# A change to a kernel

A Trainium2 kernel in Tile for eight cores. Each change is traced through the code before it is run; then its result is given, and at the end why.

## The inputs

From the reference program:

~~~python
D_MODEL = 2048
BATCH = 1
SEQ = 1024
DEPTH = 1
D_MIX = D_MODEL
SB_HEADS = 8
SB_HEAD_DIM = 128
SB_WIDTH = SB_HEADS * SB_HEAD_DIM
DF_HEADS = 8
DF_QK_DIM = 64
DF_V_DIM = 2 * DF_QK_DIM
DF_WIDTH = DF_HEADS * DF_V_DIM
ROPE_DIM = DF_QK_DIM // 4
ROPE_THETA = 500000.0
PLE_DIM = 256
Q_BLOCK = 128
NORM_EPS = 1e-6
SUBLN_EPS = 1e-5
LAMBDA_STD = 0.1
IN_SIZES = (SB_WIDTH, SB_WIDTH, SB_WIDTH, SB_WIDTH,
            DF_HEADS * 2 * DF_QK_DIM, DF_HEADS * 2 * DF_QK_DIM,
            DF_WIDTH, DF_WIDTH)
IN_COLS = sum(IN_SIZES)
kernel_name = "hybrid_stickbreak_diffattn_ple"
_drawn_inputs = setup_float32
def setup_float32(seed: int = 0) -> dict:
    key = jax.random.key(0)
    ks = jax.random.split(key, 16)
    f32 = jnp.float32
    nrm = lambda k, shape, scale: jax.random.normal(k, shape, f32) * scale
    return {
        "x": nrm(ks[0], (BATCH, SEQ, D_MODEL), 1.0),
        "p": nrm(ks[1], (DEPTH, BATCH, SEQ, PLE_DIM), 1.0),
        "norm_mix_g": 1.0 + nrm(ks[2], (DEPTH, D_MODEL), 0.02),
        "w_in": nrm(ks[3], (DEPTH, D_MODEL, IN_COLS), D_MODEL ** -0.5),
        "lambda_q1": nrm(ks[4], (DEPTH, DF_QK_DIM), LAMBDA_STD),
        "lambda_k1": nrm(ks[5], (DEPTH, DF_QK_DIM), LAMBDA_STD),
        "lambda_q2": nrm(ks[6], (DEPTH, DF_QK_DIM), LAMBDA_STD),
        "lambda_k2": nrm(ks[7], (DEPTH, DF_QK_DIM), LAMBDA_STD),
        "subln_g": 1.0 + nrm(ks[8], (DEPTH, DF_V_DIM), 0.02),
        "w_out": nrm(ks[9], (DEPTH, D_MIX, D_MODEL), D_MIX ** -0.5),
        "norm_ple_g": 1.0 + nrm(ks[10], (DEPTH, D_MODEL), 0.02),
        "w_ple_gate": nrm(ks[11], (DEPTH, D_MODEL, D_MODEL), D_MODEL ** -0.5),
        "w_ple_proj": nrm(ks[12], (DEPTH, PLE_DIM, D_MODEL), PLE_DIM ** -0.5),
        "norm_final_g": 1.0 + nrm(ks[13], (D_MODEL,), 0.02),
    }
def setup_float32(seed=0):
    import zlib
    import numpy as np
    out = dict(_drawn_inputs(seed))
    spreads = {}
    factors = {'norm_mix_g': 3.93,
     'lambda_k1': 6.312,
     'lambda_q2': 6.707,
     'subln_g': 69.371,
     'norm_ple_g': 200.0,
     'norm_final_g': 21.283,
     'p': 3.172,
     'w_ple_gate': 4.517,
     'w_ple_proj': 3.175}
    for name, (base, spread) in spreads.items():
        noise = np.random.default_rng([zlib.crc32(name.encode()), seed]).standard_normal(out[name].shape)
        drawn = base * np.exp(spread * noise) if base else spread * noise
        out[name] = __import__('jax').numpy.asarray(drawn.astype(out[name].dtype))
    for name, factor in factors.items():
        out[name] = (out[name] * factor).astype(out[name].dtype)
    return out
def setup_inputs():
    return {k: jnp.asarray(v).astype(jnp.bfloat16) for k, v in setup_float32(0).items()}
~~~

## The kernel

This version passes the check below.

~~~python
import ml_dtypes
import numpy as np
import concourse.bass as bass
from concourse.libnrt import PhysicalAddress, get_dma_mask_from_physical, logical_to_physical_core_id
from concourse import mybir
F32 = mybir.dt.float32
BF16 = mybir.dt.bfloat16
F16 = mybir.dt.float16
AF = mybir.ActivationFunctionType
OP = mybir.AluOpType
AX = mybir.AxisListType
S = 1024
D = 2048
NT = 8
KB = 16
SB_SCALE = 128 ** -0.5
DF_SCALE = 0.125
LAMBDA_INIT = 0.8 - 0.6
GROUPS = [list(range(8))]
def input_shard_spec():
    return {}
def _chip(arm):
    node = arm.node_id_4
    first = arm.logical - arm.logical % 8
    taken, to = 0, []
    phys = [logical_to_physical_core_id(first + r, node, trn_type="TRN2") for r in range(8)]
    free = {r: get_dma_mask_from_physical(arm.pa.phys, ph) for r, ph in enumerate(phys)}
    masks = {}
    for r in sorted(range(8), key=lambda r: bin(free[r]).count("1")):
        mine = [e for e in range(16) if (free[r] & ~taken) >> e & 1][:2]
        masks[r] = sum(1 << e for e in mine)
        taken |= masks[r]
    for r in range(8):
        to.append((PhysicalAddress.from_phys(phys[r], node_id=node), masks[r]))
    return arm.logical % 8, to
def _to_first(arm):
    node = arm.node_id_4
    ph = logical_to_physical_core_id(arm.logical - arm.logical % 8, node, trn_type="TRN2")
    return PhysicalAddress.from_phys(ph, node_id=node), get_dma_mask_from_physical(arm.pa.phys, ph)
def _rope_tables():
    inv = (500000.0 ** (-np.arange(0, 16, 2, dtype=np.float32) / 16.0)).astype(np.float32)
    ang = (np.arange(S, dtype=np.float32)[:, None] * inv[None, :]).astype(np.float32)
    c, s = np.cos(ang).T, np.sin(ang).T
    cos = np.ones((128, S), np.float32)
    sin = np.zeros((128, S), np.float32)
    rot = np.zeros((128, 128), np.float32)
    for base in (0, 64):
        cos[base:base + 8] = c
        cos[base + 8:base + 16] = c
        sin[base:base + 8] = s
        sin[base + 8:base + 16] = s
        for i in range(8):
            rot[base + 8 + i, base + i] = -1.0
            rot[base + i, base + 8 + i] = 1.0
    return cos, sin, rot
def kernel(tc, ins, outs):
    nc = tc.nc
    x, p, w_in = ins["x"], ins["p"], ins["w_in"]
    out = outs[0]
    pid = nc.sync.partition_id()
    cos_np, sin_np, rot_np = _rope_tables()
    cos_d = nc.inline_tensor(cos_np.astype(np.float16), name="rope_cos")
    sin_d = nc.inline_tensor(sin_np.astype(np.float16), name="rope_sin")
    rot_d = nc.inline_tensor(rot_np.astype(np.float16), name="rope_rot")
    eye_d = nc.inline_tensor(np.eye(128, dtype=np.float32), name="eye_tab")
    tri_np = np.where(np.arange(128)[None, :] <= np.arange(128)[:, None], 0.0, -1e30).astype(np.float32)
    fold_np = (np.arange(128)[None, :] % 32 == np.arange(128)[:, None] % 32).astype(np.float32)
    fold_d = nc.inline_tensor(fold_np, name="fold_tab")
    low_np = np.where(np.arange(128)[None, :] < np.arange(128)[:, None], 0.0, -1e30).astype(np.float32)
    low_d = nc.inline_tensor(low_np.astype(ml_dtypes.bfloat16), name="low_tab")
    tri_d = nc.inline_tensor(tri_np.astype(ml_dtypes.bfloat16), name="tri_tab")
    from contextlib import ExitStack
    with ExitStack() as st:
        big = st.enter_context(tc.tile_pool(name="big", bufs=1))
        con = st.enter_context(tc.tile_pool(name="con", bufs=1))
        tmp = st.enter_context(tc.tile_pool(name="tmp", bufs=2))
        sml = st.enter_context(tc.tile_pool(name="sml", bufs=4))
        psm = st.enter_context(tc.tile_pool(name="psm", bufs=2, space=bass.MemoryType.PSUM))
        K = 1024
        xT = [big.tile([128, S], BF16, name=f"xT{k}", tag=f"xT{k}", offset=k * 2 * K) for k in range(KB)]
        o = 32 * K
        wseg = {}
        for nm in ("sbk", "sbq", "dfk", "dfq", "sbg", "dfg"):
            wseg[nm] = big.tile([128, KB, 128], BF16, name="w" + nm, tag="w" + nm, offset=o)
            o += 4 * K
        wv = big.tile([128, KB, 256], BF16, name="wv", tag="wv", offset=o)
        o = 64 * K
        wo = [None] * KB
        for k in range(8):
            wo[k] = big.tile([128, D], BF16, name=f"wo{k}", tag=f"wo{k}", offset=o)
            o += 4 * K
        od = o
        xr = [big.tile([128, 2, S], BF16, name=f"xr{j}", tag=f"xr{j}", offset=od + (j % 4) * 4 * K) for j in range(8)]
        acc_a = big.tile([128, S], F32, name="acc_a", tag="acc_a", offset=od + 16 * K)
        acc_b = big.tile([128, S], F32, name="acc_b", tag="acc_b", offset=od + 20 * K)
        accb = big.tile([128, S], BF16, name="accb", tag="accb", offset=od + 24 * K)
        aoff = {}
        cur = 128 * K
        def at(nm, shape, dt, nbytes):
            nonlocal cur
            t = big.tile(shape, dt, name=nm, tag=nm, offset=cur)
            aoff[nm] = cur
            cur += nbytes
            return t
        def small(ap, shape, nm, dt=BF16, eng=None):
            t = con.tile(shape, dt, name=nm, tag=nm)
            (eng or nc.sync).dma_start(out=t[:], in_=ap)
            return t
        SEG = dict(sbq=0, sbk=1, sbv=2, sbg=3, dfq=4, dfk=5, dfv=6, dfg=7)
        w_r = w_in[0].rearrange("(kb p) n -> p kb n", p=128)
        def wsl(nm):
            return w_r[:, :, bass.ds(pid * 128 + SEG[nm] * 1024, 128)]
        gm_b = small(ins["norm_mix_g"][0].rearrange("(kb p) -> p kb", p=128), [128, KB], "gm_b", eng=nc.scalar)
        eye_f = small(eye_d[:, :], [128, 128], "eye_f", F32, nc.scalar)
        lam_t = con.tile([128, 4, 64], BF16, name="lam_t")
        for n, nm in enumerate(("lambda_q1", "lambda_k1", "lambda_q2", "lambda_k2")):
            nc.scalar.dma_start(out=lam_t[:, n, :], in_=ins[nm][:, :].to_broadcast([128, 64]))
        sub_b = small(ins["subln_g"][0].rearrange("(p o) -> p o", o=1), [128, 1], "sub_b", eng=nc.scalar)
        def wslice(nm, k0, n):
            nc.sync.dma_start(out=wseg[nm][:, k0:k0 + n, :], in_=wsl(nm)[:, k0:k0 + n, :])
        for j in range(8):
            if j % 2 == 0:
                wslice("sbk", 2 * j, 4)
                if j:
                    wslice("sbq", 2 * j, 4)
            nc.sync.dma_start_transpose(out=xr[j][:], in_=x[0, :, j * 256:(j + 1) * 256])
            if j == 0:
                wslice("sbq", 0, 4)
            if j % 2 == 1:
                wslice("dfk", 2 * j - 2, 4)
        cosT = big.tile([128, S], F16, name="cosT", tag="cosT", offset=od)
        sinT = big.tile([128, S], F16, name="sinT", tag="sinT", offset=od + 4 * K)
        wple = big.tile([128, 2, D], BF16, name="wple", tag="wple", offset=od + 24 * K)
        eye_b = con.tile([128, 128], BF16, name="eye_b")
        nc.vector.tensor_copy(eye_b[:], eye_f[:])
        eye_h = big.tile([128, 128], F16, name="eye_h", tag="eye_h", offset=od + 2 * K)
        gm = con.tile([128, KB], F32, name="gm")
        nc.vector.tensor_copy(gm[:], gm_b[:])
        ones = con.tile([128, 128], BF16, name="ones")
        nc.vector.memset(ones[:], 1.0)
        rstd = con.tile([128, NT], F32, name="rstd")
        qT = at("qT", [128, S], BF16, 2 * K)
        kT = at("kT", [128, S], BF16, 2 * K)
        rstd_bc = at("rstd_bc", [128, S], F32, 4 * K)
        sil_s = at("sil_s", [128, S], BF16, 2 * K)
        qz = [at(f"qz{c}", [128, S], F16, 2 * K) for c in range(2)]
        kd = at("kd", [128, S], F16, 2 * K)
        sil_d = at("sil_d", [128, S], BF16, 2 * K)
        v_sb = [at(f"v{t}", [128, 256], BF16, 512) for t in range(NT)]
        rec = [at(f"rec{n}", [128, 8, 2, 32], BF16, K) for n in range(2)]
        mix = at("mix", [128, 32, 2, 32], BF16, 4 * K)
        def part(i, n, sd):
            return mix[:, 4 * i:4 * i + 4 * n, sd, :]
        def split(ap):
            return ap.rearrange("p (r c) -> p r c", c=32)
        rec += [con.tile([128, 8, 2, 32], BF16, name=f"rec{n}") for n in (2, 3)]
        mhalf = con.tile([128, 1], F32, name="mhalf")
        nc.vector.memset(mhalf[:], -0.5)
        def rsqrt_pool(dst, ssum, n, eps):
            v = sml.tile([128, 1], F32, name="v", tag="v")
            nc.gpsimd.tensor_scalar(out=v[:], in0=ssum, scalar1=1.0 / n, scalar2=eps, op0=OP.mult, op1=OP.add)
            nc.gpsimd.tensor_tensor(out=dst, in0=v[:], in1=mhalf[:], op=OP.pow)
        def startup():
            kps = psm.tile([128, S], F32, name="kps", tag="s")
            qps = psm.tile([128, S], F32, name="qps", tag="s")
            dps = [psm.tile([128, 512], F32, name="dps", tag="p") for h in range(2)]
            sqs, adds = [], []
            def early(kb):
                for h in range(2):
                    nc.tensor.matmul(dps[h][:], wseg["dfk"][:, kb, :], xT[kb][:, h * 512:h * 512 + 512],
                                     start=(kb == 0), stop=(kb == KB - 1))
            for kb in range(KB):
                raw = xr[kb // 2][:, kb % 2, :]
                nc.vector.tensor_scalar(out=xT[kb][:], in0=raw, scalar1=gm[:, kb:kb + 1], scalar2=None, op0=OP.mult)
                if kb < 2:
                    nc.scalar.activation((acc_b if kb else acc_a)[:], raw, AF.Square)
                else:
                    sq = tmp.tile([128, S], BF16, name="sq", tag="w2", bufs=4)
                    nc.scalar.activation(sq[:], raw, AF.Square)
                    if kb < 12:
                        adds.append((nc.gpsimd, acc_b, sq) if kb in (3, 5, 7, 9) else (nc.vector, acc_a, sq))
                    else:
                        sqs.append(sq)
                if len(adds) > 1 or (kb > 11 and adds):
                    e, acc, sq = adds.pop(0)
                    e.tensor_tensor(out=acc[:], in0=acc[:], in1=sq[:], op=OP.add)
                if kb == 13:
                    nc.vector.tensor_tensor(out=accb[:], in0=acc_a[:], in1=acc_b[:], op=OP.add)
                    sqs.append(accb)
                for nm, ps in (("sbk", kps), ("sbq", qps)):
                    for h in range(2):
                        sl = slice(h * 512, (h + 1) * 512)
                        nc.tensor.matmul(ps[:, sl], wseg[nm][:, kb, :], xT[kb][:, sl], start=(kb == 0), stop=(kb == KB - 1))
                if kb > 3:
                    early(kb - 4)
            nc.gpsimd.tensor_copy(eye_h[:], eye_f[:])
            nc.sync.dma_start(out=cosT[:], in_=cos_d[:, :])
            nc.sync.dma_start(out=sinT[:], in_=sin_d[:, :])
            nc.sync.dma_start(out=wv[:, :, 0:128], in_=wsl("sbv"))
            nc.sync.dma_start(out=wv[:, :, 128:256], in_=wsl("dfv"))
            nc.sync.dma_start(out=wseg["dfq"][:], in_=wsl("dfq"))
            rc_ps = avb[:, 0, 0:NT]
            for t in range(NT):
                for n, sq in enumerate(sqs):
                    nc.tensor.matmul(rc_ps[:, t:t + 1], sq[:, t * 128:(t + 1) * 128], ones[:, 0:1],
                                     start=(n == 0), stop=(n == len(sqs) - 1))
            nc.vector.tensor_scalar(out=rstd[:], in0=rc_ps[:], scalar1=1.0 / D, scalar2=1e-6, op0=OP.mult, op1=OP.add)
            nc.gpsimd.tensor_tensor(out=rstd[:], in0=rstd[:], in1=mhalf[:].to_broadcast([128, NT]), op=OP.pow)
            for kb in range(12, 16):
                early(kb)
            ready.append(1)
            def wide(h):
                rp = psm.tile([128, 4, 128], F32, name="rp", tag="t", bufs=1) if h == 0 else avb
                for t in range(4):
                    nc.tensor.matmul(rp[:, t, :], rstd[:, h * 4 + t:h * 4 + t + 1].to_broadcast([128, 128]),
                                     eye_f[:], start=True, stop=True)
                nc.scalar.activation(rstd_bc[:, h * 512:h * 512 + 512], rp[:].rearrange("p a b -> p (a b)"), AF.Copy)
            def narrow(h):
                sl = slice(h * 512, h * 512 + 512)
                for ps, dst in ((kps, kT), (qps, qT)):
                    nc.vector.tensor_tensor(out=dst[:, sl], in0=ps[:, sl], in1=rstd_bc[:, sl], op=OP.mult)
            wide(0)
            wide(1)
            parts = [rope("dfk", h, dps[h], first=h == 0) for h in range(2)]
            parts[0][0]()
            parts[1][0]()
            narrow(0)
            parts[0][1]()
            fill(4.2)
            narrow(1)
            parts[0][2]()
            parts[1][1]()
            fill(2.0)
            parts[1][2]()
            fill(0.6)
        avb = psm.tile([128, 4, 128], F32, name="avb", tag="av", bufs=1)
        turns = [0, 0]
        def slot(half):
            turns[half] ^= 1
            return avb[:, 2 * half + turns[half], :]
        def load_wo(*ks):
            for k in ks:
                wo[k] = big.tile([128, D], BF16, name=f"wo{k}", tag=f"wo{k}", offset=od + (k - 8) * 4 * K)
                nc.sync.dma_start(out=wo[k][:], in_=ins["w_out"][0, k * 128:(k + 1) * 128, :])
        wg = [None] * KB
        def load_wg(*ks):
            for k in ks:
                wg[k] = big.tile([128, D], BF16, name=f"wg{k}", tag=f"wg{k}", offset=(k * 4 + 32) % 64 * K)
                nc.sync.dma_start(out=wg[k][:], in_=ins["w_ple_gate"][0, k * 128:(k + 1) * 128, :])
        later, held, ready = [], [], []
        def release():
            while held:
                held.pop(0)()
        def group(nm, h):
            ps = psm.tile([128, 512], F32, name="ps", tag="p")
            for kb in range(KB):
                nc.tensor.matmul(ps[:], wseg[nm][:, kb, :], xT[kb][:, h * 512:(h + 1) * 512],
                                 start=(kb == 0), stop=(kb == KB - 1))
                yield 0.263
            return ps
        def proj_gate(nm, h, dst):
            ps = yield from group(nm, h)
            sl = slice(h * 512, (h + 1) * 512)
            gs = tmp.tile([128, 512], F32, name="gs", tag="gs", bufs=2)
            nc.vector.scalar_tensor_tensor(out=gs[:], in0=ps[:], scalar=0.5, in1=rstd_bc[:, sl], op0=OP.mult, op1=OP.mult)
            sg = tmp.tile([128, 512], F32, name="sg", tag="gs", bufs=2)
            nc.scalar.activation(sg[:], gs[:], AF.Tanh)
            nc.vector.scalar_tensor_tensor(out=dst[:, sl], in0=sg[:], scalar=1.0, in1=gs[:], op0=OP.add, op1=OP.mult)
        def proj_v(t):
            ps = psm.tile([128, 256], F32, name="pv", tag="p")
            for kb in range(KB):
                nc.tensor.matmul(ps[:], xT[kb][:, t * 128:(t + 1) * 128], wv[:, kb, :],
                                 start=(kb == 0), stop=(kb == KB - 1))
                yield 0.131
            held.append(lambda: nc.scalar.activation(v_sb[t][:], ps[:], AF.Copy, scale=rstd[:, t:t + 1]))
            if ready:
                release()
        def rope(nm, h, ps, first=False):
            sl = slice(h * 512, (h + 1) * 512)
            if first:
                q0 = big.tile([128, 512], F16, name="q0f", tag="q0f", offset=od + 3 * K)
            else:
                q0 = tmp.tile([128, 512], F16, name="q0", tag="q0", bufs=1)
            sc = DF_SCALE if nm == "dfq" else 1.0
            qc = big.tile([128, 512], F16, name="qc", tag="qc", offset=od + 6 * K)
            qs = big.tile([128, 512], F16, name="qs", tag="qs", offset=od + 7 * K)
            def scaled():
                nc.vector.scalar_tensor_tensor(out=q0[:], in0=ps[:], scalar=sc, in1=rstd_bc[:, sl], op0=OP.mult, op1=OP.mult)
            def turn():
                nc.vector.tensor_tensor(out=qc[:], in0=q0[:], in1=cosT[:, sl], op=OP.mult)
                nc.vector.tensor_tensor(out=qs[:], in0=q0[:], in1=sinT[:, sl], op=OP.mult)
            def tail():
                pr = psm.tile([128, 512], F32, name="pr", tag="p")
                nc.tensor.matmul(pr[:], eye_h[:], qc[:], start=True, stop=False)
                nc.tensor.matmul(pr[:], rot_b[:], qs[:], start=False, stop=True)
                if nm == "dfq":
                    for c in range(2):
                        r = slice(c * 64, c * 64 + 64)
                        nc.scalar.activation(qz[c][r, sl], pr[r, :], AF.Copy)
                    if h == 1:
                        load_wo(8, 9)
                else:
                    nc.scalar.activation(kd[:, sl], pr[:], AF.Copy)
            return scaled, turn, tail
        def proj_rope(nm, h):
            ps = yield from group(nm, h)
            scaled, turn, tail = rope(nm, h, ps)
            scaled()
            turn()
            later.append([2.0, tail])
        ple = [con.tile([128, 512], BF16, name=f"ple{st_}") for st_ in range(4)]
        def embed():
            ptp = psm.tile([128, 2, 4, 32], BF16, name="ptp", tag="t", bufs=1)
            for k in range(2):
                for st_ in range(4):
                    nc.tensor.transpose(ptp[:, k, st_, :], p_s[:, st_, k * 128:(k + 1) * 128], eye_b[0:32, 0:32])
            pT = con.tile([128, 2, 4, 32], BF16, name="pT")
            nc.scalar.activation(pT[:], ptp[:], AF.Copy)
            def rest(st_):
                pq = psm.tile([128, 512], F32, name="pq", tag="p")
                for k in range(2):
                    for g in range(4):
                        nc.tensor.matmul(pq[g * 32:g * 32 + 32, :], pT[:, k, st_, :], wple[:, k, g * 512:g * 512 + 512],
                                         start=(k == 0), stop=(k == 1))
                nc.scalar.activation(ple[st_][:], pq[:], AF.Copy, scale=0.5)
                if st_ == 3:
                    load_wo(14, 15)
            for st_ in range(4):
                later.append([(3.1, 5.4, 7.0, 9.0)[st_], lambda st_=st_: rest(st_)])
            yield 0.2
        def out_proj(st_, acc):
            for n, k in enumerate((0, 1, 2, 3, 4, 5, 6, 7, 10, 11, 12, 13, 14, 15, 8, 9)):
                for g in range(4):
                    nc.tensor.matmul(acc[g * 32:g * 32 + 32, :], rec[st_][:, k % 8, k // 8, :], wo[k][:, g * 512:g * 512 + 512],
                                     start=(n == 0), stop=(n == KB - 1))
                yield 0.263
        def gate(st_, acc, hT):
            for n, k in enumerate(GORD):
                for g in range(4):
                    nc.tensor.matmul(acc[g * 32:g * 32 + 32, :], hT[:, k % 4, k // 4, :], wg[k][:, g * 512:g * 512 + 512],
                                     start=(n == 0), stop=(n == KB - 1))
                yield 0.263
        def row_rsqrt(st_, s2, half):
            tot = avb[:, 2 + st_ % 2, 0:1]
            m = 1.0 / (half * half)
            nc.tensor.matmul(tot, fold[:], s2[:], start=True, stop=True)
            v = sml.tile([128, 1], F32, name="vr", tag="v")
            nc.vector.tensor_scalar(out=v[:], in0=tot, scalar1=m / D, scalar2=m * 1e-6, op0=OP.mult, op1=OP.add)
            r = sml.tile([128, 1], F32, name="rr_", tag="rown")
            nc.gpsimd.tensor_tensor(out=r[:], in0=v[:], in1=mhalf[:], op=OP.pow)
            return r
        def finish(st_, wait):
            for _ in range(wait):
                yield
            acc = psm.tile([128, 512], F32, name="oacc", tag="p")
            streams.append((f"o{st_}", out_proj(st_, acc)))
            while f"o{st_}" not in done:
                yield
            if st_ < 2:
                hh = con.tile([128, 512], F32, name=f"hh{st_}")
            else:
                hh = big.tile([128, 512], F32, name=f"hh{st_}", tag=f"hh{st_}", offset=aoff["qT" if st_ == 2 else "kT"])
            hg = tmp.tile([128, 512], BF16, name="hg", tag="w2", bufs=4)
            jk = tmp.tile([128, 512], BF16, name="jkh", tag="rb", bufs=1)
            s2 = sml.tile([128, 1], F32, name="s2h", tag="s2")
            nc.vector.tensor_tensor(out=hh[:], in0=acc[:], in1=xl[:, st_, :], op=OP.add)
            nc.vector.tensor_tensor(out=hg[:], in0=hh[:], in1=gple[:], op=OP.mult)
            nc.scalar.activation(jk[:], hh[:], AF.Square, accum_out=s2[:])
            yield
            yield
            yield
            tp = psm.tile([128, 4, 128], BF16, name="htp", tag="t", bufs=1)
            for j in range(4):
                nc.tensor.transpose(tp[:, j, :], hg[:, j * 128:j * 128 + 128], eye_b[:])
            hT = con.tile([128, 4, 4, 32], BF16, name=f"hT{st_ % 2}", tag=f"hT{st_ % 2}")
            nc.scalar.activation(hT[:].rearrange("p j g c -> p j (g c)"), tp[:], AF.Copy)
            r = row_rsqrt(st_, s2, 0.5)
            yield
            acc = psm.tile([128, 512], F32, name="gacc", tag="p")
            streams.append((f"g{st_}", gate(st_, acc, hT)))
            while f"g{st_}" not in done:
                yield
            jk = tmp.tile([128, 512], BF16, name="jkf", tag="rb", bufs=1)
            s2 = sml.tile([128, 1], F32, name="s2f", tag="s2")
            th = tmp.tile([128, 512], F32, name="th", tag="gs", bufs=2)
            h2g = tmp.tile([128, 512], F32, name="h2g", tag="gs", bufs=2)
            nc.scalar.activation(th[:], acc[:], AF.Tanh, scale=r[:])
            nc.vector.scalar_tensor_tensor(out=th[:], in0=th[:], scalar=1.0, in1=ple[st_][:], op0=OP.add, op1=OP.mult)
            nc.vector.tensor_tensor(out=hh[:], in0=hh[:], in1=th[:], op=OP.add)
            nc.scalar.activation(jk[:], hh[:], AF.Square, accum_out=s2[:])
            nc.vector.tensor_tensor(out=h2g[:], in0=hh[:], in1=gfin[:], op=OP.mult)
            yield
            yield
            yield
            yield
            r = row_rsqrt(st_, s2, 1.0)
            yield
            res = xl[:, st_, :]
            nc.vector.tensor_scalar(out=res[:, 0:256], in0=h2g[:, 0:256], scalar1=r[:], scalar2=None, op0=OP.mult)
            nc.scalar.activation(res[:, 256:512], h2g[:, 256:512], AF.Copy, scale=r[:])
            if st_ == 1:
                while not sent:
                    yield
                gather(0, 2, xl[:, 0:2, :].rearrange("p a b -> p (a b)"), aoff["sil_s"])
            elif st_ > 1:
                gather(st_, 1, res, (64 if st_ == 2 else 72) * K)
        def gather(st_, cnt, mine, off):
            every = big.tile([128, 8, cnt * 512], BF16, name=f"every{st_}", tag=f"every{st_}", offset=off)
            def write(h, r0, r1, src):
                for g in range(4):
                    rows = out[0, (st_ + h) * 256:(st_ + h) * 256 + 256, g * 512:g * 512 + 512].rearrange("(r t) c -> t r c", r=8)
                    nc.sync.dma_start(out=rows[:, r0:r1, :], in_=src(slice(g * 32, g * 32 + 32), slice(h * 512, h * 512 + 512)))
            with tc.collective(replica_groups=GROUPS, shared_outs=[every[:]], sems=1, alternate_barrier_sems=True) as cc:
                for arm in tc.SwitchCoreId([mybir.EngineType.Pool, mybir.EngineType.SP], n=256):
                    me = arm.logical % 8
                    if me:
                        pa, mask = _to_first(arm)
                        cc.remote_dma(every[:, me, :], mine, remote_sem=cc.sems[0], pid=pa.pnc, routing_id=pa.rid,
                                      dma_engine_mask=mask)
                    else:
                        cc.wait_entry_barrier(synchronizes=[every[:]])
                        n = 0
                        for r in range(1, 8):
                            ph = logical_to_physical_core_id(arm.logical + r, arm.node_id_4, trn_type="TRN2")
                            n += bin(get_dma_mask_from_physical(ph, arm.pa.phys)).count("1")
                        for h in range(cnt):
                            write(h, 0, 1, lambda ps, cs: mine[ps, cs].rearrange("p (o c) -> p o c", o=1))
                        cc.wait_inc(cc.sems[0], n, acquire=[every[:]])
                        for h in range(cnt):
                            write(h, 1, 8, lambda ps, cs: every[ps, 1:8, cs])
        streams = [(f"v{t}", proj_v(t)) for t in range(4)] + [("dfq0", proj_rope("dfq", 0)), ("embed", embed())]
        streams += [("sbg0", proj_gate("sbg", 0, sil_s)), ("dfg0", proj_gate("dfg", 0, sil_d))]
        streams += [("v4", proj_v(4)), ("v5", proj_v(5)), ("dfq1", proj_rope("dfq", 1)), ("sbg1", proj_gate("sbg", 1, sil_s))]
        streams += [("v6", proj_v(6)), ("v7", proj_v(7)), ("dfg1", proj_gate("dfg", 1, sil_d))]
        done = set()
        freed = dict(dfq1=(3,), v7=(6, 7), sbg1=(4,), dfg1=(5, 8, 9, 10, 11, 12, 13, 14, 15))
        def step():
            nm, g = streams[0]
            try:
                cost = next(g)
            except StopIteration:
                streams.pop(0)
                done.add(nm)
                if nm in freed:
                    load_wg(*freed[nm])
                return 0.0
            if ready:
                for e in later:
                    e[0] -= cost
            for e in [e for e in later if e[0] <= 0]:
                later.remove(e)
                e[1]()
            return cost
        debt = [0.0]
        def fill(us):
            debt[0] = max(debt[0], -0.8) + us
            while debt[0] > 0 and streams:
                debt[0] -= step()
        def need(*names):
            for nm in names:
                while nm not in done:
                    debt[0] -= step()
        def flush():
            if any(e[1].__name__ == "tail" for e in later):
                fill(2.0)
            for e in [e for e in later if e[1].__name__ == "tail"]:
                later.remove(e)
                e[1]()
        def sb_a(i):
            W = (i + 1) * 128
            z = psm.tile([128, S], F32, name="z", tag="s")
            for c0 in range(0, W, 512):
                c1 = min(W, c0 + 512)
                last = c1 == W
                nc.tensor.matmul(z[:, c0:c1], qT[:, i * 128:(i + 1) * 128], kT[:, c0:c1], start=True, stop=not last)
                if last:
                    nc.tensor.matmul(z[:, i * 128:W], eye_b[:], low_b[:], start=False, stop=True)
            nb = tmp.tile([128, S], F32, name="nb", tag="f4")
            nc.scalar.activation(nb[:, 0:W], z[:, 0:W], AF.Tanh, scale=-0.5 * SB_SCALE)
            nc.scalar.activation(nb[:, 0:W], nb[:, 0:W], AF.Copy, scale=0.5, bias=0.5)
            yield
            P = tmp.tile([128, S + 8], F32, name="P", tag="P", bufs=1)
            nc.vector.memset(P[:, W:W + 1], 1.0)
            nc.vector.tensor_tensor_scan(out=P[:, 0:W][:, ::-1], data0=nb[:, 0:W][:, ::-1],
                                         data1=zero[:, 0:1].to_broadcast([128, W]), initial=1.0, op0=OP.mult, op1=OP.add)
            w = tmp.tile([128, S], BF16, name="w", tag="w2", bufs=4)
            nc.vector.tensor_tensor(out=w[:, 0:W], in0=P[:, 1:W + 1], in1=P[:, 0:W], op=OP.subtract)
            yield
            tp = psm.tile([128, S], BF16, name="tp", tag="t", bufs=1)
            for j in range(i + 1):
                nc.tensor.transpose(tp[:, j * 128:(j + 1) * 128], w[:, j * 128:(j + 1) * 128], eye_b[:])
            wT = tmp.tile([128, S], BF16, name="wT", tag="w2", bufs=4)
            nc.scalar.activation(wT[:, 0:W], tp[:, 0:W], AF.Copy)
            need(f"v{i}")
            yield
            av = slot(0)
            for j in range(i + 1):
                nc.tensor.matmul(av[:], v_sb[j][:, 0:128], wT[:, j * 128:(j + 1) * 128], start=(j == 0), stop=(j == i))
            nc.scalar.activation(part(i, 1, 0), split(av), AF.Copy)
            yield
            yield
            yield
        def mixing(h):
            sl = slice(h * 256, (h + 1) * 256)
            o0 = h % 2 * 256
            nc.vector.tensor_tensor(out=part(2 * h, 2, 0), in0=part(2 * h, 2, 0), in1=split(sil_s[:, sl]), op=OP.mult)
            tq = psm.tile([128, 256], BF16, name="tq", tag="t", bufs=1)
            for j in range(2):
                nc.tensor.transpose(tq[:, j * 128:(j + 1) * 128], on_all[:, o0 + j * 128:o0 + j * 128 + 128], eye_b[:])
            nc.vector.scalar_tensor_tensor(out=part(2 * h, 2, 1), in0=split(tq[:]), scalar=gsub[:, 0:1], in1=split(sil_d[:, sl]),
                                           op0=OP.mult, op1=OP.mult)
        def df_a(i):
            need("dfq0", *(("dfq1",) if i > 3 else ()))
            flush()
            W = (i + 1) * 128
            pp = tmp.tile([128, 2, S], BF16, name="pp", tag="f4")
            sm = sml.tile([128, 2], F32, name="sm", tag="sm")
            nm = sml.tile([128, 2], F32, name="nm", tag="nm")
            for c in range(2):
                s = psm.tile([128, S], F32, name="s", tag="s")
                for c0 in range(0, W, 512):
                    c1 = min(W, c0 + 512)
                    last = c1 == W
                    nc.tensor.matmul(s[:, c0:c1], qz[c][:, i * 128:(i + 1) * 128], kd[:, c0:c1], start=True, stop=not last)
                    if last:
                        nc.tensor.matmul(s[:, i * 128:W], eye_b[:], tri_b[:], start=False, stop=True)
                nc.vector.tensor_reduce(out=nm[:, c:c + 1], in_=s[:, 0:W], axis=AX.X, op=OP.max, negate=True)
                nc.scalar.activation(pp[:, c, 0:W], s[:, 0:W], AF.Exp, bias=nm[:, c:c + 1], accum_out=sm[:, c:c + 1])
                if c == 0:
                    fill(0.4)
            yield
            rc = sml.tile([128, 2], F32, name="rc", tag="rc")
            nc.vector.reciprocal(rc[:], sm[:])
            rr = sml.tile([128, 1], F32, name="rr", tag="rr")
            nc.vector.scalar_tensor_tensor(out=rr[:], in0=sm[:, 0:1], scalar=nlam[:, 0:1], in1=rc[:, 1:2], op0=OP.mult, op1=OP.mult)
            a = tmp.tile([128, S], BF16, name="a", tag="w2", bufs=4)
            nc.vector.scalar_tensor_tensor(out=a[:, 0:W], in0=pp[:, 1, 0:W], scalar=rr[:, 0:1], in1=pp[:, 0, 0:W], op0=OP.mult, op1=OP.add)
            yield
            tp = psm.tile([128, S], BF16, name="tp", tag="t", bufs=1)
            for j in range(i + 1):
                nc.tensor.transpose(tp[:, j * 128:(j + 1) * 128], a[:, j * 128:(j + 1) * 128], eye_b[:])
            aT = tmp.tile([128, S], BF16, name="aT", tag="w2", bufs=4)
            nc.scalar.activation(aT[:, 0:W], tp[:, 0:W], AF.Copy)
            need(f"v{i}")
            yield
            av = slot(0)
            for j in range(i + 1):
                nc.tensor.matmul(av[:], aT[:, j * 128:(j + 1) * 128], v_sb[j][:, 128:256], start=(j == 0), stop=(j == i))
            ss = sml.tile([128, 1], F32, name="ss2", tag="ss")
            jk = tmp.tile([128, 128], F32, name="jk", tag="rb", bufs=1)
            nc.scalar.activation(jk[:], av[:], AF.Square, scale=rc[:, 0:1], accum_out=ss[:])
            r2 = sml.tile([128, 1], F32, name="r2", tag="r2")
            rsqrt_pool(r2[:], ss[:], 128, 1e-5)
            nc.gpsimd.tensor_tensor(out=r2[:], in0=r2[:], in1=rc[:, 0:1], op=OP.mult)
            yield
            nc.scalar.activation(on_all[:, (i % 4) * 128:(i % 4) * 128 + 128], av[:], AF.Copy, scale=r2[:])
            yield
            yield
        on_all = con.tile([128, 512], BF16, name="on_all")
        zero = con.tile([128, 1], F32, name="zero")
        nc.gpsimd.memset(zero[:], 0.0)
        for c in range(2):
            nc.gpsimd.memset(qz[c][:], 0.0)
        rot_b = small(rot_d[:, :], [128, 128], "rot_b", F16)
        tri_b = small(tri_d[:, :], [128, 128], "tri_b")
        low_b = small(low_d[:, :], [128, 128], "low_b")
        fold = small(fold_d[:, :], [128, 128], "fold", F32)
        def a2a(st_):
            dst = rec[st_]
            with tc.collective(replica_groups=GROUPS, shared_outs=[dst[:]], sems=1, alternate_barrier_sems=True) as cc:
                for arm in tc.SwitchCoreId([mybir.EngineType.Pool], n=256):
                    me, to = _chip(arm)
                    cc.remote_dma_fused([
                        bass.RemoteDMATransfer(
                            dma_engine_mask=mask, srcs=[mix[:, st_ * 8 + r, :, :]],
                            dsts=[bass.Dst(dst[:, me, :, :], rid=pa.rid, pnc=pa.pnc, write_sem=cc.sems[0].sem)])
                        for r, (pa, mask) in enumerate(to)])
                cc.wait_inc(cc.sems[0], 16, acquire=[dst[:]])
        GORD = (0, 1, 2, 3, 6, 7, 4, 5, 8, 9, 10, 11, 12, 13, 14, 15)
        manual = tc.manual_schedule(engines={mybir.EngineType.PE, mybir.EngineType.Activation, mybir.EngineType.DVE})
        manual.__enter__()
        startup()
        for nm in ("sbg", "dfg"):
            nc.sync.dma_start(out=wseg[nm][:], in_=wsl(nm))
        p_s = con.tile([32, 4, 256], BF16, name="p_s")
        nc.sync.dma_start(out=p_s[:], in_=p[0, 0].rearrange("(s q) c -> q s c", s=4)[bass.ds(pid * 32, 32), :, :])
        xl = con.tile([128, 4, 512], BF16, name="xl")
        nc.sync.dma_start(out=wple[:], in_=ins["w_ple_proj"][0].rearrange("(kb p) n -> p kb n", p=128))
        for k in range(8):
            nc.sync.dma_start(out=wo[k][:], in_=ins["w_out"][0, k * 128:(k + 1) * 128, :])
        gple = con.tile([128, 512], BF16, name="gple")
        gfin = con.tile([128, 512], BF16, name="gfin")
        for g in range(4):
            rs, cs = slice(g * 32, g * 32 + 32), slice(g * 512, (g + 1) * 512)
            nc.sync.dma_start(out=xl[rs, :, :], in_=x[0].rearrange("(s q) c -> q s c", s=4)[bass.ds(pid * 32, 32), :, cs])
            nc.sync.dma_start(out=gple[rs, :], in_=ins["norm_ple_g"][:, cs].to_broadcast([32, 512]))
            nc.sync.dma_start(out=gfin[rs, :], in_=ins["norm_final_g"][cs].rearrange("(o d) -> o d", o=1).to_broadcast([32, 512]))
        load_wo(12, 13, 10, 11)
        load_wg(0, 1, 2)
        gsub = con.tile([128, 1], F32, name="gsub")
        nc.vector.tensor_scalar(out=gsub[:], in0=sub_b[:], scalar1=1.0 - LAMBDA_INIT, scalar2=None, op0=OP.mult)
        def scalars():
            nlam = con.tile([128, 1], F32, name="nlam")
            d12 = con.tile([128, 2], F32, name="d12")
            jl = tmp.tile([128, 64], F32, name="jl", tag="rb", bufs=1)
            for c in range(2):
                nc.vector.scalar_tensor_tensor(out=jl[:], in0=lam_t[:, 2 * c, :], scalar=1.0, in1=lam_t[:, 2 * c + 1, :],
                                               op0=OP.mult, op1=OP.mult, accum_out=d12[:, c:c + 1])
            e12 = con.tile([128, 2], F32, name="e12")
            nc.scalar.activation(e12[:], d12[:], AF.Exp)
            nc.vector.scalar_tensor_tensor(out=nlam[:], in0=e12[:, 1:2], scalar=-LAMBDA_INIT, in1=e12[:, 0:1], op0=OP.add, op1=OP.subtract)
            return nlam
        seq = [(kind, i) for kind in "sd" for i in range(4)] + [("s", i) for i in range(4, 8)] + [("d", i) for i in (4, 5, 7, 6)]
        amount = [1.8] * 8 + [2.5] * 8 + [1.5] * 4
        nlam = None
        live = []
        chains, sent = [], []
        def pump():
            for c in list(chains):
                if next(c, c) is c:
                    chains.remove(c)
        def stage(n, st):
            if 0 <= n < len(live):
                g, at_ = live[n]
                if at_ == st:
                    next(g, None)
                    live[n][1] += 1
        for n in range(len(seq) + 4):
            f = amount[n]
            if n == 4:
                nlam = scalars()
            stage(n - 3, 4)
            stage(n - 2, 2)
            stage(n - 1, 1)
            if n < len(seq):
                kind, i = seq[n]
                live.append([(sb_a if kind == "s" else df_a)(i), 0])
                stage(n, 0)
            fill(f * 0.6)
            stage(n - 3, 5)
            stage(n - 2, 3)
            fill(f * 0.4)
            for k in range(3):
                if n == 8 + 2 * k + (2 if k == 2 else 0) + (2 if k == 2 else 0):
                    need(f"sbg{k // 2}", f"dfg{k // 2}")
                    mixing(k)
                    a2a(k)
                    chains.append(finish(k, 2))
            pump()
        while later:
            debt[0] -= step()
        mixing(3)
        a2a(3)
        sent.append(1)
        chains.append(finish(3, 5))
        debt[0] = 0.0
        while chains:
            fill(0.8)
            pump()
        manual.__exit__(None, None, None)
~~~

## The check

Each version is built for the chip and then run in the instruction-level simulator with its race detector on. The run must end, and the outputs must be finite and agree with the reference within bounds. A version can fail by a data race, a semaphore race, a deadlock, NaN or inf, wrong values, a read of memory that it has not written, or a refusal by the build. The simulator fills memory that was never written with NaN and refuses most reads of bytes that still belong to an earlier tile. Tile gives a tile its slot at its first write; tiles of one tag take their slots in the order in which the code first writes them, while other ready work may be reordered; a deadlock over slots is found when the kernel is built. The race detector takes semaphore waits and drains, with what follows from them, as order. Queue order serves between TensorE's matmuls and transposes, except in the row-tile case below; on another engine it does not order a compute instruction's write after an earlier compute instruction's read, whatever the distance. It also counts as data races, when nothing orders them, two engines on one PSUM bank and 32-partition quadrant, reads included; two matmuls from different row tiles of one tiling mode into one bank and quadrant; and two Pool instructions in which different Q7 cores both read or both write the same 16 partitions, the cores being counted from each operand's start partition. A wait on an engine's compute instruction covers its earlier compute instructions. Most reads of SBUF or PSUM bytes last written under another tensor's name are refused, padding included.

## Change 1, to the kernel above

~~~diff
--- before.py
+++ after.py
@@ -334,16 +334,23 @@
                     nc.tensor.matmul(acc[g * 32:g * 32 + 32, :], rec[st_][:, k % 8, k // 8, :], wo[k][:, g * 512:g * 512 + 512],
                                      start=(n == 0), stop=(n == KB - 1))
                 yield 0.263
-        def gate(st_, acc, hT):
-            for n, k in enumerate(GORD):
-                for g in range(4):
-                    nc.tensor.matmul(acc[g * 32:g * 32 + 32, :], hT[:, k % 4, k // 4, :], wg[k][:, g * 512:g * 512 + 512],
-                                     start=(n == 0), stop=(n == KB - 1))
-                yield 0.263
+        closed = []
+        def gate(st_, accs, hT):
+            wd = 512 // len(accs)
+            for h, acc in enumerate(accs):
+                for n, k in enumerate(GORD):
+                    for g in range(4):
+                        c0 = g * 512 + h * wd
+                        nc.tensor.matmul(acc[g * 32:g * 32 + 32, :], hT[:, k % 4, k // 4, :], wg[k][:, c0:c0 + wd],
+                                         start=(n == 0), stop=(n == KB - 1))
+                    yield 0.263 / len(accs)
+                closed.append((st_, h))
         def row_rsqrt(st_, s2, half):
             tot = avb[:, 2 + st_ % 2, 0:1]
             m = 1.0 / (half * half)
-            nc.tensor.matmul(tot, fold[:], s2[:], start=True, stop=True)
+            nh = s2.shape[1]
+            for h in range(nh):
+                nc.tensor.matmul(tot, fold[:], s2[:, h:h + 1], start=(h == 0), stop=(h == nh - 1))
             v = sml.tile([128, 1], F32, name="vr", tag="v")
             nc.vector.tensor_scalar(out=v[:], in0=tot, scalar1=m / D, scalar2=m * 1e-6, op0=OP.mult, op1=OP.add)
             r = sml.tile([128, 1], F32, name="rr_", tag="rown")
@@ -362,10 +369,10 @@
                 hh = big.tile([128, 512], F32, name=f"hh{st_}", tag=f"hh{st_}", offset=aoff["qT" if st_ == 2 else "kT"])
             hg = tmp.tile([128, 512], BF16, name="hg", tag="w2", bufs=4)
             jk = tmp.tile([128, 512], BF16, name="jkh", tag="rb", bufs=1)
-            s2 = sml.tile([128, 1], F32, name="s2h", tag="s2")
+            s2 = sml.tile([128, 2], F32, name="s2h", tag="s2")[:, 0:1]
             nc.vector.tensor_tensor(out=hh[:], in0=acc[:], in1=xl[:, st_, :], op=OP.add)
             nc.vector.tensor_tensor(out=hg[:], in0=hh[:], in1=gple[:], op=OP.mult)
-            nc.scalar.activation(jk[:], hh[:], AF.Square, accum_out=s2[:])
+            nc.scalar.activation(jk[:], hh[:], AF.Square, accum_out=s2)
             yield
             yield
             yield
@@ -376,23 +383,27 @@
             nc.scalar.activation(hT[:].rearrange("p j g c -> p j (g c)"), tp[:], AF.Copy)
             r = row_rsqrt(st_, s2, 0.5)
             yield
-            acc = psm.tile([128, 512], F32, name="gacc", tag="p")
-            streams.append((f"g{st_}", gate(st_, acc, hT)))
-            while f"g{st_}" not in done:
+            nh = 2 if st_ == 3 else 1
+            wd = 512 // nh
+            accs = [psm.tile([128, wd], F32, name="gacc", tag="p") for _ in range(nh)]
+            streams.append((f"g{st_}", gate(st_, accs, hT)))
+            s2 = sml.tile([128, 2], F32, name="s2f", tag="s2")[:, 0:nh]
+            for n, acc in enumerate(accs):
+                while (st_, n) not in closed:
+                    yield
+                if n == 0:
+                    tg = "f4" if st_ == 3 else "gs"
+                    th = tmp.tile([128, 512], F32, name="th", tag=tg, bufs=2)
+                    h2g = tmp.tile([128, 512], F32, name="h2g", tag=tg, bufs=2)
+                    jk = tmp.tile([128, 512], BF16, name="jkf", tag="rb", bufs=1)
+                cs = slice(n * wd, n * wd + wd)
+                nc.scalar.activation(th[:, cs], acc[:], AF.Tanh, scale=r[:])
+                nc.vector.scalar_tensor_tensor(out=th[:, cs], in0=th[:, cs], scalar=1.0, in1=ple[st_][:, cs], op0=OP.add, op1=OP.mult)
+                nc.vector.tensor_tensor(out=hh[:, cs], in0=hh[:, cs], in1=th[:, cs], op=OP.add)
+                nc.scalar.activation(jk[:, cs], hh[:, cs], AF.Square, accum_out=s2[:, n:n + 1])
+                nc.vector.tensor_tensor(out=h2g[:, cs], in0=hh[:, cs], in1=gfin[:, cs], op=OP.mult)
+            for _ in range(4):
                 yield
-            jk = tmp.tile([128, 512], BF16, name="jkf", tag="rb", bufs=1)
-            s2 = sml.tile([128, 1], F32, name="s2f", tag="s2")
-            th = tmp.tile([128, 512], F32, name="th", tag="gs", bufs=2)
-            h2g = tmp.tile([128, 512], F32, name="h2g", tag="gs", bufs=2)
-            nc.scalar.activation(th[:], acc[:], AF.Tanh, scale=r[:])
-            nc.vector.scalar_tensor_tensor(out=th[:], in0=th[:], scalar=1.0, in1=ple[st_][:], op0=OP.add, op1=OP.mult)
-            nc.vector.tensor_tensor(out=hh[:], in0=hh[:], in1=th[:], op=OP.add)
-            nc.scalar.activation(jk[:], hh[:], AF.Square, accum_out=s2[:])
-            nc.vector.tensor_tensor(out=h2g[:], in0=hh[:], in1=gfin[:], op=OP.mult)
-            yield
-            yield
-            yield
-            yield
             r = row_rsqrt(st_, s2, 1.0)
             yield
             res = xl[:, st_, :]
@@ -611,7 +622,7 @@
             nc.vector.scalar_tensor_tensor(out=nlam[:], in0=e12[:, 1:2], scalar=-LAMBDA_INIT, in1=e12[:, 0:1], op0=OP.add, op1=OP.subtract)
             return nlam
         seq = [(kind, i) for kind in "sd" for i in range(4)] + [("s", i) for i in range(4, 8)] + [("d", i) for i in (4, 5, 7, 6)]
-        amount = [1.8] * 8 + [2.5] * 8 + [1.5] * 4
+        amount = [1.8] * 8 + [2.5] * 8 + [2.0] * 3
         nlam = None
         live = []
         chains, sent = [], []
@@ -625,7 +636,7 @@
                 if at_ == st:
                     next(g, None)
                     live[n][1] += 1
-        for n in range(len(seq) + 4):
+        for n in range(len(seq) + 3):
             f = amount[n]
             if n == 4:
                 nlam = scalars()
@@ -636,21 +647,26 @@
                 kind, i = seq[n]
                 live.append([(sb_a if kind == "s" else df_a)(i), 0])
                 stage(n, 0)
+            if n == 17:
+                stage(n - 2, 3)
+            mixed = {10: (0, 1), 17: (2,), 18: (3,)}.get(n, ())
+            if mixed:
+                need(f"sbg{mixed[0] // 2}", f"dfg{mixed[0] // 2}")
+                for k in mixed:
+                    mixing(k)
+                if n == 18:
+                    break
             fill(f * 0.6)
             stage(n - 3, 5)
             stage(n - 2, 3)
             fill(f * 0.4)
-            for k in range(3):
-                if n == 8 + 2 * k + (2 if k == 2 else 0) + (2 if k == 2 else 0):
-                    need(f"sbg{k // 2}", f"dfg{k // 2}")
-                    mixing(k)
-                    a2a(k)
-                    chains.append(finish(k, 2))
+            for k in mixed:
+                a2a(k)
+                chains.append(finish(k, 2 + 3 * (k == 1)))
             pump()
+        a2a(3)
         while later:
             debt[0] -= step()
-        mixing(3)
-        a2a(3)
         sent.append(1)
         chains.append(finish(3, 5))
         debt[0] = 0.0
~~~

### Trace

1. Diff hunk by hunk.
 - `gate` takes `accs`, loops over column parts of width `wd`, and appends `(st_, h)` to `closed`.
 - `row_rsqrt` sums `nh` columns of `s2` in `avb[:, 2 + st_ % 2, 0:1]`.
 - `s2h` becomes a [128,2] tile used through `[:, 0:1]`, tag "s2".
 - The gate tail of `finish` runs per part: two [128,256] PSUM tiles of tag "p" for `st_ == 3`, with `th`/`h2g` in tag "f4" there and "gs" otherwise.
 - `amount` has 19 entries and the loop has 19 trips.
 - `mixing` moves to n = 10 (0 and 1), 17 (2) and 18 (3, then `break`); `a2a` follows the fills; `finish(1, 5)`; `a2a(3)` comes before the `later` drain.

2. Loop bounds. `seq` has 4+4+4+4 = 16 entries, so n runs 0..18 and `amount` has 8+8+3 = 19. Block m runs stages 0, 1, 2, 3 and 4 at trips m, m+1, m+2, m+2 and m+3. The d blocks sit at 4..7 (d0..d3), then 12, 13, 14 and 15 for d4, d5, d7 and d6.

3. Does each `mixing` come after the blocks it reads?
 - `mixing(0)` and `mixing(1)` need d3's `on_all` write, `stage(7, 4)`, which opens n = 10. All four 128-column parts then hold d0..d3, and d4 overwrites part 0 only at n = 15. `need("sbg0", "dfg0")` gives columns 0..511 of both gates, which covers h = 0 and 1.
 - `mixing(2)` needs d5's stage 4, at n = 16; it runs at 17. By then d7 has written columns 384..511, while h = 2 reads 0..255.
 - `mixing(3)` needs d6's stage 4 at n = 18, which needs stage 3 to have run at 17. There `stage(n - 3, 4)` finishes d7, `stage(15, 2)` makes `aT`, the new `stage(n - 2, 3)` runs `av`, and the later identical call finds `at_ == 4` and does nothing. At n = 18 `stage(15, 4)` writes columns 256..383 before `mixing(3)` reads 256..511.
 The unfinished generators hold only bare yields.

4. Collective order. It remains a2a 0, 1, 2, 3, then gather 0, 2, 3, on every core alike. Two a2a now stand back to back at n = 10; they have separate `dst` (rec0, rec1) and separate rows of `mix` (0..7 and 8..15), and each ends in its own `wait_inc(..., 16)`. No Pool instruction of a peer's send depends on a later one of the receiver's. The internals of the entry barrier are not printed; the order through it is the same as before.

5. Does `every0` cover live bytes? At `sil_s` it takes 8·1024·2 = 16 KiB: sil_s 2, qz 4, kd 2, sil_d 2, v 4, rec 2, which ends exactly at `mix`. `gather(0)` waits for `sent`, set after `mixing(3)` and `a2a(3)`, and follows o0 and o1, the readers of rec0 and rec1.

6. `every2` lies over wo0 and wo1, which o3 still reads. Is o3 traced first? `finish(2, 2)` is pumped at n = 17, then appends o2 in final pump 2; `finish(3, 5)` appends o3 in final pump 6. o2 costs 16·0.263 = 4.2 against fills of 0.8, so it ends no sooner than about pump 7, and g2 is appended four pumps later. Streams are FIFO, so o3 ends before g2, and `gather(2)` follows g2. Closed by `while f"g{st_}"`'s replacement, `while (st_, n) not in closed`.

7. PSUM tag "p", two slots. First writes near the end go o1, o2, g0, o3, g1, g2, g3a, g3b. A full stream spans more than five pumps, so the reader of tile m is emitted before tile m+2 is first written. The new case is g3b, which needs g2's slot: g3a is 16 steps of 0.1315 = 2.1, at least two fills, so the pump that emits g2's Tanh comes between. Its scale `r` was made earlier. g3a took g1's slot, already read. No cycle.
 The two halves are separate tiles, each padded to a bank, so Tanh on g3a and matmuls into g3b do not share a bank. The Trainium skill's PSUM page states that collisions go by bank and quadrant; these two tiles, live together, share no bank.

8. Column index: `c0 = g * 512 + h * wd` with wd = 256 gives 0, 256, 512, ... 1792, the last slice ending at 2048. Row group g, columns `cs` of `ple`, `gfin` and `hh` use the same split. Each half starts its own group with n == 0 and stops at n == 15. For wd = 512 this is the old code.

9. `closed`: half 0 is appended on the resume that starts half 1; half 1 just before StopIteration. For other `st_`, (st_, 0) arrives with completion. Nothing polls a key that never comes.

10. Slots of "gs" (2). Chain 1's `h2g` is last read five pumps after g1 closes (four yields, rsqrt, one yield). g2 needs 17 calls at about three per fill, so it closes at that pump or later, and chain 1 stands before chain 2 in `chains`. For g3 the half gate would close too early for that, but its tiles take "f4" (2 slots), whose last users, `pp` of d7 and d6, are read well before.
 Tag "rb" has one slot: chain 3's `jk` lives across two halves. Does another rb tile get a first write between? Chain 2's `jkf` is emitted when g2 closes, before g3a closes; no chain remains after. Closed.

11. `hT0`/`hT1` have one slot each. hT2's copy is traced about three pumps after o2, while g0 still reads hT0; ACT then waits for g0. The remaining PE work up to g0's end is the htp transposes, `row_rsqrt`'s matmul and g0 itself; of these `row_rsqrt`'s matmul needs `s2`, whose Square is ahead of the copy on ACT. So PE advances and ACT is freed. The same holds for hT3 behind g1.

12. `row_rsqrt`. `s2.shape[1]` is on an access pattern, which carries a shape; nh = 1 for s2h. For nh = 2, two adjacent matmuls go into one column, first with start: the Trainium skill's PSUM page has start clear the written bits and the next add. Other `avb` columns keep their data, and no av group is open across it. Both columns of `s2f` are written by `accum_out=s2[:, n:n + 1]` before being read; column 1 of s2h is never read. fp32 operands as in the N = 1 form.

13. Space, with each tile rounded to 32 bytes. big: 156·1024 = 159744. con: about 25184. tmp: w2 8192 + f4 8192 + P 4128 + gs 4096 + q0 1024 + rb 1024 = 26656. sml: nine tags × 4 × 32 = 1152. Total 212736 against about 212,800. The s2 tag goes from 4 to 8 bytes, inside its 32, so nothing grows. `th` needs 2 KiB in an f4 slot of 4 KiB.

14. `ple[st_]` and `later`: `rest` entries fire within 9.0 of step cost after `embed`, before dfg0, v4 and v5 are all through; g0 is far later. `a2a(3)` ahead of `while later` shares nothing with it.

15. Weighing. No fault was found. The riskiest new access is g3b's first write into g2's bank under two "p" slots, closed by the pump between g3a's steps; next is d6's early `stage(n - 2, 3)`, closed by `at_ == st`. What remains open is unseen builder behaviour with adjacent collectives. The forecast is that the version passes.

Verdict before the run: it passes the check (chance of passing: 83 in 100).

### Result

The version passed the check.

## Why change 1 passed

A near version deadlocked:

~~~text
concourse.bass_interp.DeadlockException: Deadlock detected!
Tile h2g_3864 (needed by I-3943, InstTensorTensor from kernel.py::402) is waiting for a slot of tag 'gs' of pool 'tmp' (bufs=2); all of that tag's slots are held by h2g_2887, th_3863.
If the tiles on a line above must be live at the same time, raise bufs= for their tag or give some of them another tag.
Core 0, ins I-3994, InstTensorScalarPtr from kernel.py::355 deadlocked waiting for instruction I-3943, InstTensorTensor from kernel.py::402 to start in instruction I-3994
[cut]
~~~

From that version to this one:

~~~diff
--- before.py
+++ after.py
@@ -389,10 +389,12 @@
             streams.append((f"g{st_}", gate(st_, accs, hT)))
             s2 = sml.tile([128, 2], F32, name="s2f", tag="s2")[:, 0:nh]
-            th = tmp.tile([128, 512], F32, name="th", tag="gs", bufs=2)
-            h2g = tmp.tile([128, 512], F32, name="h2g", tag="gs", bufs=2)
-            jk = tmp.tile([128, 512], BF16, name="jkf", tag="rb", bufs=1)
             for n, acc in enumerate(accs):
                 while (st_, n) not in closed:
                     yield
+                if n == 0:
+                    tg = "f4" if st_ == 3 else "gs"
+                    th = tmp.tile([128, 512], F32, name="th", tag=tg, bufs=2)
+                    h2g = tmp.tile([128, 512], F32, name="h2g", tag=tg, bufs=2)
+                    jk = tmp.tile([128, 512], BF16, name="jkf", tag="rb", bufs=1)
                 cs = slice(n * wd, n * wd + wd)
                 nc.scalar.activation(th[:, cs], acc[:], AF.Tanh, scale=r[:])
~~~

The likeliest break was the two-slot tag `"gs"`. With `st_ == 3`, the gate's first half closes after 16 × 0.1315 = 2.1 of step cost, about three `fill(0.8)` pumps. The previous chain's `h2g` is last read, by `res[...]`, five pumps after its own gate closes. So chain 3 would write its `th` and `h2g` before that read is issued.

The near version did this. `h2g_3864` waits for a slot held by `h2g_2887` and `th_3863`. By the hunk headers, `kernel.py::402` is the `h2g` multiply and `kernel.py::355` is the `tensor_scalar` in `row_rsqrt`. Likely, I-3994 is the older chain's `row_rsqrt`: it stands behind I-3943 on VectorE, whose order `manual_schedule` keeps, and without its `r` the older `h2g` is never read and released. The message does not name the chains.

The line that keeps it right is `tg = "f4" if st_ == 3 else "gs"`. The last users of "f4", `pp` of d7 and d6, are read at trips 15 and 16, before the final loop. The deciding rule: a tile takes its slot at its first write, as the stated check says, and holds it until its last access, read or write, has finished.

For `st_` 0 to 2 a whole gate needs 17 calls, so "gs" is free in time.

The trace in hindsight. The forecast was right. Step 10 decided it: it compared the five pumps with the gate's 17 calls and saw that "the half gate would close too early for that, but its tiles take "f4"", which is the near version's fault. Recounted, 16 × 0.263 = 4.21 is not finished in five fills with the closing call included, so g2 closes at that pump or later. The space sum of step 13 also recounts to 212736 bytes. Step 7's order of first writes is false. `o1` closes in the fills of n = 17, so the stream list is empty until final pump 2 appends g0 and then o2; g1 follows in pump 4, before o3 in pump 6. The order is o1, g0, o2, g1, o3, g2, g3a, g3b, so g3a takes o3's slot, not g1's, and g0, run on the debt left by two idle fills, spans four fills, not more than five. Step 11's claim that `hT2`'s copy is traced while g0 still reads `hT0`, and the same for `hT3` behind g1, falls with it: g0 is issued before o2, and g1 before o3. The conclusions of both steps stand, since each older reader is still issued before the slot's next first write. Step 15 ranked the "p" slots as riskiest, ahead of the "gs" slots. The pass settles step 15's doubt about adjacent collectives for the build and the simulator; on a chip it is not run.

To carry over. When work is split so that its first part finishes sooner, recount for every tag with few slots whether the new first write is issued before the previous user's last read, since a manually kept engine order can turn that into a slot deadlock, as it does where that read needs work that stands behind the write.
